# A change to a kernel

A Trainium2 kernel in raw Bass. Each change is traced through the code before it is run; then its result is given, and at the end why.

## The inputs

From the reference program:

~~~python
D_MODEL = 1024
BATCH = 1
SEQ = 256
DEPTH = 1
HEAD_DIM = 64
DIL_GROUPS = ((128, 1), (512, 4), (2048, 16))
N_DIL_GROUPS = 3
DIL_HEADS = 4
MOBA_HEADS = 8
MOBA_BLOCK = 256
MOBA_TOPK = 3
MOBA_Q_CHUNK = 16
N_SELF_HEADS = N_DIL_GROUPS * DIL_HEADS + MOBA_HEADS
REL_BUCKETS = 32
REL_MAX_DIST = 2048
N_MEM = 256
CROSS_HEADS = 4
CROSS_HEAD_DIM = 128
PEER_HEADS = 8
PEER_N_KEYS = 128
PEER_N_EXPERTS = PEER_N_KEYS * PEER_N_KEYS
PEER_KEY_DIM = 256
PEER_TOPK = 16
PEER_TOKEN_CHUNK = 128
RMS_EPS = 1e-6
NEG_INF = -1e30
DIL_WIDTH = N_DIL_GROUPS * 3 * DIL_HEADS * HEAD_DIM
MOBA_WIDTH = 3 * MOBA_HEADS * HEAD_DIM
GATE_WIDTH = 2 * D_MODEL
IN_COLS = DIL_WIDTH + MOBA_WIDTH + GATE_WIDTH
kernel_name = 'hybrid_dilated_moba_peer_layer'
_drawn_inputs = setup_inputs
def setup_inputs(seed: int = 0) -> dict:
    key = jax.random.key(seed)
    ks = jax.random.split(key, 20)
    f32 = jnp.float32
    D = D_MODEL
    def nrm(k, shape, scale):
        return jax.random.normal(k, shape, f32) * scale
    def gain(k, shape):
        return 1.0 + 0.05 * jax.random.normal(k, shape, f32)
    wa = DIL_HEADS * HEAD_DIM
    wb = MOBA_HEADS * HEAD_DIM
    wc = CROSS_HEADS * CROSS_HEAD_DIM
    return {
        'x': nrm(ks[0], (BATCH, SEQ, D), 1.0),
        'mem': nrm(ks[1], (BATCH, N_MEM, D), 1.0),
        'rel_bias': nrm(ks[2], (REL_BUCKETS, N_SELF_HEADS), 0.5),
        'g_mix': gain(ks[3], (DEPTH, D)),
        'w_in': nrm(ks[4], (DEPTH, D, IN_COLS), D ** -0.5),
        'b_gate': nrm(ks[5], (DEPTH, GATE_WIDTH), 0.02),
        'w_branch_a': nrm(ks[6], (DEPTH, wa, D), wa ** -0.5),
        'w_branch_b': nrm(ks[7], (DEPTH, wb, D), wb ** -0.5),
        'w_out': nrm(ks[8], (DEPTH, D, D), D ** -0.5),
        'g_cross': gain(ks[9], (DEPTH, D)),
        'g_mem': gain(ks[10], (DEPTH, D)),
        'w_q_cross': nrm(ks[11], (DEPTH, D, wc), D ** -0.5),
        'w_kv_cross': nrm(ks[12], (DEPTH, D, 2 * wc), D ** -0.5),
        'w_o_cross': nrm(ks[13], (DEPTH, wc, D), wc ** -0.5),
        'g_ffn': gain(ks[14], (DEPTH, D)),
        'w_q_peer': nrm(ks[15], (DEPTH, D, PEER_HEADS * PEER_KEY_DIM), D ** -0.5),
        'peer_sub_keys': nrm(ks[16], (DEPTH, 2, PEER_N_KEYS, PEER_KEY_DIM // 2), (PEER_KEY_DIM // 2) ** -0.5),
        'peer_u': nrm(ks[17], (DEPTH, PEER_N_EXPERTS, D), D ** -0.5),
        'peer_v': nrm(ks[18], (DEPTH, PEER_N_EXPERTS, D), 0.5),
        'g_final': gain(ks[19], (D,)),
    }
def setup_inputs(seed=0):
    import zlib
    import numpy as np
    out = dict(_drawn_inputs(seed))
    spreads = {}
    factors = {'b_gate': 5.849, 'g_cross': 2.932}
    for name, (base, spread) in spreads.items():
        noise = np.random.default_rng([zlib.crc32(name.encode()), seed]).standard_normal(out[name].shape)
        drawn = base * np.exp(spread * noise) if base else spread * noise
        out[name] = jnp.asarray(drawn.astype(out[name].dtype))
    for name, factor in factors.items():
        out[name] = (out[name] * factor).astype(out[name].dtype)
    return out
~~~

## The kernel

This version passes the check below. Parts that the changes do not touch are left out, as marked.

~~~python
from contextlib import ExitStack
import numpy as np
import concourse.bass as bass
from concourse import mybir
ALU = mybir.AluOpType
ACT = mybir.ActivationFunctionType
AX = mybir.AxisListType
F32 = mybir.dt.float32
F32R = mybir.dt.float32r
U32 = mybir.dt.uint32
P = 128
D = 1024
S = 256
TILES = S // P
CHUNKS = D // P
HEAD_DIM = 64
DIL_HEADS, DIL_GROUPS = 4, 3
MOBA_HEADS = 8
SELF_HEADS = DIL_HEADS * DIL_GROUPS + MOBA_HEADS
SOFTMAXES = DIL_HEADS + MOBA_HEADS
CROSS_HEADS, CROSS_DIM = 4, 128
# ... lines 22 to 27 stand in the diff
PAIRS = sum(n * w for _, n, w in PAIR_ROWS)
PANEL = 2048
PANELS = ([f"qkv{j}" for j in range(15)] + [f"gate{j}" for j in range(8)]
          + ["branch_a", "branch_b0", "branch_b1", "kv0", "kv1"] + [f"out{j}" for j in range(4)] + ["kv2", "kv3"]
          + [f"qcross{j}" for j in range(2)] + [f"ocross{j}" for j in range(2)]
# ... lines 33 to 44 stand in the diff
        return [g * DIL_HEADS + r for g in range(DIL_GROUPS)]
# ... lines 46 to 52 left out
def product_order():
    order = []
    def add(name, engine):
# ... lines 56 to 108 left out
PRODUCTS = product_order()
PLACE = {name: n for n, (name, _) in enumerate(PRODUCTS)}
TAKER = {name: "dve" if e == "both" else e for name, e in PRODUCTS}
def taken_count(name):
    return sum(1 for other, _ in PRODUCTS[:PLACE[name] + 1] if TAKER[other] == TAKER[name])
def high_count(name):
    return sum(1 for _, e in PRODUCTS[:PLACE[name] + 1] if e == "both")
# ... lines 116 to 141 stand in the diff
        neg_max = sb("neg_max", [P, SOFTMAXES, TILES])
# ... lines 143 to 150 left out
        meansq = sb("meansq", [P, 5, TILES])
# ... lines 152 to 177 stand in the diff
            if len(shape) == 1:
                return flat
            names = "abc"[:len(shape)]
            return flat.rearrange(f"p ({' '.join(names)}) -> p {' '.join(names)}",
                                  **{k: v for k, v in zip(names, shape)})
# ... lines 183 to 185 left out
        bias = part(7680, SELF_HEADS, S)
# ... lines 187 to 195 left out
        mem_rows = part(20480, TILES, D)
        qcT = part(0, CROSS_HEADS, S)
# ... lines 198 to 212 stand in the diff
        small_in = sem("small_in")
        x_loaded = [sem(f"x_loaded{t}") for t in range(TILES)]
        mem_loaded = sem("mem_loaded")
        panel_in = [sem(f"panel_in{i}") for i in range(RAW_RING)]
        w_hi_ready = sem("w_hi_ready")
        w_lo_ready = sem("w_lo_ready")
# ... lines 219 to 225 stand in the diff
        sumsq_ready = sem("sumsq_ready")
# ... lines 227 to 229 left out
        xn_ready = sem("xn_ready")
# ... lines 231 to 240 left out
        merged_ready = sem("merged_ready")
        c_max_ready = sem("c_max_ready")
        c_neg_ready = sem("c_neg_ready")
# ... lines 244 to 260 stand in the diff
            return ps[:, PLACE[name] % BANKS, :]
# ... lines 262 to 267 stand in the diff
            return gates[:, 2 * j:2 * j + 2, :]
        def merged(c):
            return gates[:, c:c + 2, :]
        def wait_apart(eng, semaphore, value):
            eng.wait_ge(semaphore, value)
            eng.nop(nofuse=True)
        block = ctx.enter_context(nc.Block())
        @block.sync
        def _(sp):
            def load_panel(n):
                if n >= RAW_RING:
                    sp.wait_ge(w_lo_ready, n - RAW_RING + 1)
                sp.dma_start(raw[:, n % RAW_RING, :], panels[n]).then_inc(panel_in[n % RAW_RING], 16)
            for t in range(TILES):
                sp.dma_start(x[:, t, :], x_in[0, t * P:(t + 1) * P, :]).then_inc(x_loaded[t], 16)
            sp.dma_start(ident[:], ident_in).then_inc(first_in, 16)
# ... lines 284 to 290 stand in the diff
            sp.dma_start(keys_rows, keys_in.rearrange("p k c -> k p c")).then_inc(small_in, 16)
            sp.dma_start(mem_rows, mem_in.rearrange("b (t p) d -> p (b t) d", p=P)).then_inc(mem_loaded, 16)
            for n, name in enumerate(PANELS):
# ... lines 294 to 296 left out
                if name == "qkv4":
                    sp.wait_ge(taken["dve"], taken_count("line"))
# ... lines 299 to 301 left out
                if name == "qkv7":
                    sp.wait_ge(line_out, 16)
# ... lines 304 to 317 stand in the diff
            def begin(name):
                n = PLACE[name]
                if n >= BANKS:
                    before = PRODUCTS[n - BANKS][0]
                    pe.wait_ge(taken[TAKER[before]], taken_count(before))
                return bank(name)
            def panel(name):
                n = PANELS.index(name)
                pe.wait_ge(w_lo_ready, n + 1)
                return w_hi[:, n % SPLIT_RING, :], w_lo[:, n % SPLIT_RING, :]
            def split_product(dst, stationary, moving, first, last):
                pe.matmul(dst, stationary[0], moving[0], start=first, stop=False)
                pe.matmul(dst, stationary[0], moving[1], start=False, stop=False)
                return pe.matmul(dst, stationary[1], moving[0], start=False, stop=last)
            def cut(pair, *index):
                return tuple(part[index] for part in pair)
# ... lines 334 to 451 left out
            for n in range(CROSS_HEADS + 1):
# ... lines 453 to 460 left out
                if n >= 1:
                    b = begin(f"cross_o{n - 1}")
                    all_taken(f"cross_probs_t{n - 1}")
                    for m in range(TILES):
                        mm = pe.matmul(b[:, 0:S], cV[:, m, (n - 1) * P:n * P],
                                       c_probsT[:, (n - 1) % 2, m * S:(m + 1) * S],
                                       start=(m == 0), stop=(m == TILES - 1))
                    mm.then_inc(product_ready, 1)
            all_taken(f"cross_o{CROSS_HEADS - 1}")
            for t in range(TILES):
                for j in range(2):
                    w = panel(f"ocross{j}")
                    b = begin(f"ocross{j}_{t}")
                    for k in range(CROSS_HEADS):
                        mm = split_product(b, cut(o, slice(None), k, slice(t * P, (t + 1) * P)),
                                           cut(w, slice(None), slice(k * 512, (k + 1) * 512)),
                                           k == 0, k == CROSS_HEADS - 1)
# ... lines 478 to 502 stand in the diff
                    for t in range(TILES):
                        for p in range(2):
                            mm = pe.matmul(b[:, (2 * t + p) * P:(2 * t + p + 1) * P],
# ... lines 506 to 519 stand in the diff
            def split_panel(n):
                act.wait_ge(panel_in[n % RAW_RING], 16 * (n // RAW_RING + 1))
                if n >= SPLIT_RING:
                    act.wait_ge(product_ready, PLACE[last_product_of_panel(PANELS[n - SPLIT_RING])] + 1)
                nc.scalar.copy(w_hi[:, n % SPLIT_RING, :], raw[:, n % RAW_RING, :]).then_inc(w_hi_ready, 1)
                split[0] += 1
            def pace(name):
                while split[0] <= min(PANELS.index(name) + 2, len(PANELS) - 1):
                    split_panel(split[0])
# ... lines 529 to 544 left out
            def load_sqrt_table():
                nc.scalar.activation(spare[:, 0:1], row_sum[:, 0, 0:1], ACT.Sqrt)
# ... lines 547 to 625 left out
            for h in range(CROSS_HEADS):
                b = take(f"cross_score{h}")
                act.wait_ge(c_neg_ready, h + 1)
                for t in range(TILES):
                    i = nc.scalar.activation(c_probs[:, h, t * S:(t + 1) * S], b[:, t * S:(t + 1) * S], ACT.Exp,
                                             bias=c_neg[:, h, t:t + 1], scale=CROSS_DIM ** -0.5,
                                             accum_out=c_sum[:, h, t:t + 1])
                took(i)
            load_sqrt_table()
            for h in range(CROSS_HEADS):
                b = take(f"cross_o{h}")
                nc.scalar.copy(o_hi[:, h, :], b[:, 0:S]).then_inc(high_ready, 1)
            for j in range(2):
                pace(f"ocross{j}")
            for t in range(TILES):
                act.wait_ge(taken["dve"], taken_count(f"ocross1_{t}"))
                nc.scalar.activation(y[:, t, :], x[:, t, :], ACT.Square,
# ... lines 643 to 687 stand in the diff
                dve.wait_ge(product_ready, PLACE[name] + 1)
                return bank(name)
            def took(instruction):
                instruction.then_inc(taken["dve"], 1)
            split = [0]
            def split_panel(n):
                dve.wait_ge(w_hi_ready, n + 1)
                nc.vector.tensor_tensor(w_lo[:, n % SPLIT_RING, :], raw[:, n % RAW_RING, :],
                                        w_hi[:, n % SPLIT_RING, :].bitcast(F32), ALU.subtract
                                        ).then_inc(w_lo_ready, 1)
                split[0] += 1
            def pace(name):
                while split[0] <= min(PANELS.index(name) + 2, len(PANELS) - 1):
                    split_panel(split[0])
# ... lines 702 to 816 left out
            for h in range(CROSS_HEADS + 2):
# ... lines 818 to 830 left out
                if h >= 2:
                    b = take(f"cross_o{h - 2}")
                    dve.wait_ge(high_ready, high_count(f"cross_o{h - 2}"))
# ... lines 834 to 837 left out
            for t in range(TILES):
                for j in range(2):
                    b = take(f"ocross{j}_{t}")
                    xs = x[:, t, j * 512:(j + 1) * 512]
# ... lines 842 to 863 stand in the diff
                nc.vector.match_replace(key_rest[:, 0, :], ranked[:, 0, 0, 0:8], key_cur[:, 0, :], -3e38)
                step(nc.vector.match_replace(key_rest[:, 1, :], ranked[:, 0, 1, 0:8], key_cur[:, 1, :], -3e38))
# ... lines 866 to 873 left out
                at = 0
                for row, rows, width in PAIR_ROWS:
# ... lines 876 to 879 left out
                    at += rows * width
# ... lines 881 to 949 stand in the diff
                nc.vector.tensor_scalar(meansq[:, n, t:t + 1], sumsq[:, n, t:t + 1], 1.0 / D, EPS, ALU.mult, ALU.add
                                        ).then_inc(meansq_ready, 1)
# ... lines 952 to 964 stand in the diff
                pool.wait_ge(taken["act"], taken_count(f"gate{j}"))
                g = gate_pair(j)
                nc.gpsimd.tensor_scalar(g, g, 0.5, 0.5, ALU.mult, ALU.add).then_inc(gates_ready, 1)
            for c in range(4):
                pool.wait_ge(taken["dve"], taken_count(f"branchB{c}"))
# ... lines 970 to 972 left out
            for c in range(4):
                pool.wait_ge(merged_hi, c + 1)
# ... lines 975 to 991 stand in the diff
        return copy(ckT[:, 2 * j:2 * j + 2, :].rearrange("p a b -> p (a b)"), b)
# ... lines 993 to 1014 left out
def shape_constants():
# ... lines 1016 to 1018 left out
    for at in range(LINE):
# ... lines 1020 to 1023 left out
        for head in range(SELF_HEADS):
            group = head // DIL_HEADS
# ... lines 1026 to 1036 stand in the diff
    a = {k: np.asarray(v) for k, v in inputs.items()}
    w_in = a["w_in"][0]
    kv = column_panels(a["w_kv_cross"][0])
    panels = np.ascontiguousarray(np.concatenate([
# ... lines 1041 to 1045 left out
    gain_cols = np.concatenate([a[g].reshape(-1, P).T for g in ("g_mem", "g_mix", "g_cross", "g_ffn", "b_gate")], axis=1)
# ... lines 1047 to 1055 stand in the diff
    nc = bacc.Bacc("TRN2", target_bir_lowering=False, num_devices=1)
# ... lines 1057 to 1062 left out
~~~

## The check

Each version is built for the chip and then run in the instruction-level simulator with its race detector on. The run must end, and the outputs must be finite and agree with the reference within bounds. A version can fail by a data race, a semaphore race, a deadlock, NaN or inf, wrong values, a read of memory that it has not written, or a refusal by the build. The simulator fills memory that was never written with NaN and refuses most reads of bytes that still belong to an earlier tile. The race detector takes semaphore waits and drains, with what follows from them, as order. Queue order serves between TensorE's matmuls and transposes, except in the row-tile case below; on another engine it does not order a compute instruction's write after an earlier compute instruction's read, whatever the distance. It also counts as data races, when nothing orders them, two engines on one PSUM bank and 32-partition quadrant, reads included; two matmuls from different row tiles of one tiling mode into one bank and quadrant; and two Pool instructions in which different Q7 cores both read or both write the same 16 partitions, the cores being counted from each operand's start partition. A wait on an engine's compute instruction covers its earlier compute instructions. Most reads of SBUF or PSUM bytes last written under another tensor's name are refused, padding included.

## Change 1, to the kernel above

~~~diff
--- before.py
+++ after.py
@@ -22,6 +22,7 @@
 PEER_HEADS, PEER_KEYS, TOPK = 8, 128, 16
 EPS = 1e-6
 MASKED = -1e30
+ROUNDER = 1.5 * 2.0 ** 23
 LINE = 383
 LINE_PAD = 384
 PAIR_ROWS = [(0, 1, 16), (1, 1, 8), (2, 1, 5), (3, 1, 4), (4, 1, 3), (5, 3, 2), (8, 8, 1)]
@@ -33,12 +34,9 @@
           + [f"qpeer{j}" for j in range(PEER_HEADS)])
 RAW_RING = 2
 SPLIT_RING = 3
-RING = 8
-GROUP = 2
-DIAGS = 4
-FIRST_UNIT = [[], [], [], [0], [1], [2], [3], [4], [5, 6, 7]]
-FIRST_SOFTMAX = 1
-SECOND_ROUTE = 5
+EXPERT_RING = 4
+EXPERT_PANELS = 2 * PEER_KEYS
+TOKENS = 4
 BANKS = 4
 def self_softmax_heads(r):
     if r < DIL_HEADS:
@@ -116,26 +114,21 @@
 def last_product_of_panel(panel):
     return {"branch_a": "branchA3", "branch_b0": "branchB1", "branch_b1": "branchB3",
             "ocross0": "ocross0_1", "ocross1": "ocross1_1"}.get(panel, panel)
-def build(nc, x_in, mem_in, rel_bias, panels, keys_in, experts, gain_cols, gain_rows, ident_in,
+def build(nc, x_in, mem_in, rel_bias, panels, keys_in, expert_panels, gain_cols, final_gain, ident_in,
           onehot_in, mask_in, iota_in, out):
     with ExitStack() as ctx:
-        def sb(name, shape, dt=F32):
-            return ctx.enter_context(nc.sbuf_tensor(name, shape, dt))
+        def sb(name, shape, dt=F32, scope=ctx):
+            return scope.enter_context(nc.sbuf_tensor(name, shape, dt))
         def sem(name):
             return ctx.enter_context(nc.semaphore(name))
         line_dram = nc.dram_tensor("line_scratch", [P, SELF_HEADS, LINE_PAD], F32)
-        x = sb("x", [P, TILES, D])
-        raw = sb("raw", [P, RAW_RING, PANEL])
-        w_hi = sb("w_hi", [P, SPLIT_RING, PANEL], F32R)
-        w_lo = sb("w_lo", [P, SPLIT_RING, PANEL], F32R)
         h_hi = sb("h_hi", [P, CHUNKS, S], F32R)
         h_lo = sb("h_lo", [P, CHUNKS, S], F32R)
-        o_hi = sb("o_hi", [P, CHUNKS, S], F32R)
-        o_lo = sb("o_lo", [P, CHUNKS, S], F32R)
         ident = sb("ident", [P, P])
         gains = sb("gains", [P, 48])
         half_b = sb("half_b", [P, 16])
-        iota = sb("iota", [P, PAIRS])
+        key_iota = sb("key_iota", [P, PEER_KEYS])
+        iota = key_iota[:, 0:PAIRS]
         keysT = sb("keysT", [P, 2, PEER_KEYS])
         qpT = sb("qpT", [P, 2, 2, S])
         work = sb("work", [P, TOPK * PAIRS])
@@ -152,26 +145,29 @@
         root = sb("root", [P, 5, TILES])
         rstd = sb("rstd", [P, 5, TILES])
         spare = sb("spare", [P, 1])
-        key_cur = sb("key_cur", [P, 2, PEER_KEYS])
-        key_rest = sb("key_rest", [P, 2, PEER_KEYS])
         ranked = sb("ranked", [P, 2, 2, TOPK])
         ranked_i = sb("ranked_i", [P, 2, TOPK], U32)
         pairs = sb("pairs", [P, 2, PAIRS])
         pairs_rest = sb("pairs_rest", [P, PAIRS])
+        unit_sum = sb("unit_sum", [P, TILES * PEER_HEADS])
+        unit_inv = sb("unit_inv", [P, TILES * PEER_HEADS])
+        near_key = sb("near_key", [P, 2, TOKENS])
         top = sb("top", [P, TOPK])
         top_at = sb("top_at", [P, TOPK], U32)
         top_atf = sb("top_atf", [P, TOPK])
-        expert_f = sb("expert_f", [P, TOPK])
-        expert = sb("expert", [P, 2, TOPK], U32)
-        neg_top = sb("neg_top", [P, 1])
-        top_exp = sb("top_exp", [P, TOPK])
-        top_sum = sb("top_sum", [P, 1])
-        top_inv = sb("top_inv", [P, 1])
-        gate = sb("gate", [P, TOPK])
-        dots = sb("dots", [P, TOPK])
-        acts = sb("acts", [P, TOPK])
-        diag = sb("diag", [P, DIAGS, P])
-        arena = sb("arena", [P, 22528])
+        with ExitStack() as front:
+            arena = sb("arena", [P, 22528], F32, front)
+            w_hi = sb("w_hi", [P, SPLIT_RING, PANEL], F32R, front)
+            w_lo = sb("w_lo", [P, SPLIT_RING, PANEL], F32R, front)
+            raw = sb("raw", [P, RAW_RING, PANEL], F32, front)
+            x = sb("x", [P, TILES, D], F32, front)
+            o_hi = sb("o_hi", [P, CHUNKS, S], F32R, front)
+            o_lo = sb("o_lo", [P, CHUNKS, S], F32R, front)
+        e_raw = sb("e_raw", [P, EXPERT_RING, D])
+        e_hi = sb("e_hi", [P, EXPERT_RING, D], F32R)
+        e_lo = sb("e_lo", [P, EXPERT_RING, D], F32R)
+        activity = sb("activity", [P, PEER_KEYS * S])
+        late = sb("late", [P, D])
         def part(at, *shape):
             n = int(np.prod(shape))
             flat = arena[:, at:at + n]
@@ -198,15 +194,25 @@
         c_probs = part(1024, CROSS_HEADS, TILES * S)
         c_probsT = part(3072, 2, TILES * S)
         cross_xn = part(5120, TILES, D)
-        ffn_xn = part(7168, TILES, D)
+        ffn_xn = part(14336, TILES, D)
         ckT = part(9216, CROSS_HEADS, S)
         cV = part(10240, TILES, CROSS_HEADS * CROSS_DIM)
         pick = work[:].rearrange("p (k c) -> p k c", k=TOPK)
-        ring = part(0, RING, 2 * D)
-        scores = arena[:, 16384:16384 + TILES * PEER_HEADS * 2 * PEER_KEYS]
-        h_rows = part(20480, TILES, D)
-        g_ffn_row = part(11264, D)
-        g_final_row = raw[:, (len(PANELS) - 2) % RAW_RING, 0:D]
+        query_space = qpT[:].rearrange("p a b c -> p (a b c)")
+        key_cur = query_space[:, 0:2 * PEER_KEYS].rearrange("p (a k) -> p a k", a=2)
+        key_rest = query_space[:, 2 * PEER_KEYS:4 * PEER_KEYS].rearrange("p (a k) -> p a k", a=2)
+        CHOSEN = TILES * PEER_HEADS * TOPK
+        chosen_score = query_space[:, 512:512 + CHOSEN]
+        chosen_expert = query_space[:, 768:768 + CHOSEN]
+        first_key = work[:, 0:S]
+        second_key = work[:, S:2 * S]
+        chosen_weight = work[:, 2 * S:3 * S]
+        first_onehot = query_space.rearrange("p (s t k) -> p s t k", s=2, t=TOKENS)
+        second_onehot = late[:].rearrange("p (s t k) -> p s t k", s=2, t=TOKENS)
+        LAST = PEER_KEYS - TILES * PEER_HEADS * 2 * PEER_KEYS // S
+        scores = activity[:, LAST * S:PEER_KEYS * S]
+        out_rows = activity[:, 0:TILES * D].rearrange("p (t c) -> p t c", t=TILES)
+        g_final_row = activity[:, TILES * D:(TILES + 1) * D]
         ps = ctx.enter_context(nc.psum_tensor("ps", [P, BANKS, 512], F32))
         y = ctx.enter_context(nc.psum_tensor("y", [P, TILES, D], F32))
         first_in = sem("first_in")
@@ -219,7 +225,6 @@
         high_ready = sem("high_ready")
         line_out = sem("line_out")
         bias_in = sem("bias_in")
-        rows_in = sem("rows_in")
         final_row_in = sem("final_row_in")
         product_ready = sem("product_ready")
         taken = {"act": sem("taken_act"), "dve": sem("taken_dve")}
@@ -244,17 +249,27 @@
         c_exp_ready = sem("c_exp_ready")
         c_inv_ready = sem("c_inv_ready")
         c_probs_ready = sem("c_probs_ready")
-        h_rows_ready = sem("h_rows_ready")
         route_step = sem("route_step")
-        top_ready = sem("top_ready")
-        top_exp_ready = sem("top_exp_ready")
-        gate_step = sem("gate_step")
-        experts_ready = sem("experts_ready")
-        slot_in = [sem(f"slot_in{i}") for i in range(RING)]
-        slot_free = sem("slot_free")
-        dots_ready = sem("dots_ready")
-        acts_ready = sem("acts_ready")
-        diag_ready = sem("diag_ready")
+        routed = sem("routed")
+        exps_ready = sem("exps_ready")
+        weight_step = sem("weight_step")
+        chosen_ready = sem("chosen_ready")
+        expert_in = [sem(f"expert_in{i}") for i in range(EXPERT_RING)]
+        expert_hi_ready = sem("expert_hi_ready")
+        expert_lo_ready = sem("expert_lo_ready")
+        hidden_done = sem("hidden_done")
+        hidden_taken = sem("hidden_taken")
+        chosen_turned = sem("chosen_turned")
+        chosen_step = sem("chosen_step")
+        first_onehot_ready = sem("first_onehot_ready")
+        near_key_ready = sem("near_key_ready")
+        second_onehot_ready = sem("second_onehot_ready")
+        weights_done = sem("weights_done")
+        weighted = sem("weighted")
+        active_hi_ready = sem("active_hi_ready")
+        active_lo_ready = sem("active_lo_ready")
+        mixed = sem("mixed")
+        tile_done = sem("tile_done")
         final_ready = sem("final_ready")
         out_done = sem("out_done")
         def bank(name):
@@ -262,6 +277,12 @@
         NORM = {"mix": 0, "mem": 1, "cross": 2, "ffn": 3, "final": 4}
         UNITS = TILES * PEER_HEADS
         SMALL = 5
+        TOKEN_GROUPS = S // TOKENS
+        ids_bank = len(PRODUCTS) % BANKS
+        def hidden_bank(r):
+            return ps[:, (len(PRODUCTS) + r) % BANKS, :]
+        def weights_bank(r):
+            return ps[:, (ids_bank + 1 + r) % BANKS, :]
         def gate_pair(j):
             if j in GATE_AFTER_SCORES.values():
                 return qpT[:, j, :, :]
@@ -284,7 +305,7 @@
             sp.dma_start(gains[:], gain_cols).then_inc(first_in, 16)
             load_panel(0)
             load_panel(1)
-            sp.dma_start(iota[:], iota_in).then_inc(small_in, 16)
+            sp.dma_start(key_iota[:], iota_in).then_inc(small_in, 16)
             sp.dma_start(rel_sb[0:rel_bias.shape[0]], rel_bias).then_inc(small_in, 16)
             sp.dma_start(onehot[0:rel_bias.shape[0]], onehot_in).then_inc(small_in, 16)
             sp.dma_start(line_mask[0:SELF_HEADS], mask_in).then_inc(small_in, 16)
@@ -304,14 +325,21 @@
                     sp.dma_start(bias, bass.AP(line_dram, P - 1, [[SELF_HEADS * LINE_PAD - 1, P],
                                                                   [LINE_PAD, SELF_HEADS], [1, S]])
                                  ).then_inc(bias_in, 16)
-                if name == "qcross0":
-                    sp.wait_ge(merged_ready, CHUNKS // 2)
-                    sp.dma_start(g_ffn_row, gain_rows[0:1].to_broadcast([P, D])).then_inc(rows_in, 16)
-            sp.wait_ge(w_lo_ready, len(PANELS) - 1)
-            sp.dma_start(g_final_row, gain_rows[1:2].to_broadcast([P, D])).then_inc(final_row_in, 16)
+            def load_expert_panel(n, r):
+                sp.dma_start(e_raw[:, r, :], expert_panels[bass.ds(n, 1)].rearrange("a p c -> p (a c)")
+                             ).then_inc(expert_in[r], 16)
+            sp.wait_ge(taken["dve"], taken_count(f"cross_o{CROSS_HEADS - 1}"))
+            for r in range(EXPERT_RING):
+                load_expert_panel(r, r)
+            with sp.Fori(1, EXPERT_PANELS // EXPERT_RING) as turn:
+                for r in range(EXPERT_RING):
+                    sp.wait_ge(expert_lo_ready, turn * EXPERT_RING + (r + 1 - EXPERT_RING))
+                    load_expert_panel(turn * EXPERT_RING + r, r)
+            sp.wait_ge(active_lo_ready, PEER_KEYS // 2)
+            sp.dma_start(g_final_row, final_gain.to_broadcast([P, D])).then_inc(final_row_in, 16)
             for t in range(TILES):
                 sp.wait_ge(final_ready, t + 1)
-                sp.dma_start(out[0, t * P:(t + 1) * P, :], x[:, t, :]).then_inc(out_done, 16)
+                sp.dma_start(out[0, t * P:(t + 1) * P, :], out_rows[:, t, :]).then_inc(out_done, 16)
             sp.wait_ge(out_done, 16 * TILES)
         @block.tensor
         def _(pe):
@@ -478,25 +506,15 @@
                     mm.then_inc(product_ready, 1)
             turn("ffn", ffn_xn)
             all_taken("turn_ffn3")
-            def use_group(u, t, g):
-                pe.wait_ge(diag_ready, u * (TOPK // GROUP) + (g + 1))
-                for s in range(g * GROUP, (g + 1) * GROUP):
-                    for half in range(2):
-                        at = D + half * 512
-                        mm = pe.matmul(y[:, t, half * 512:(half + 1) * 512], diag[:, s % DIAGS, :],
-                                       ring[:, s % RING, at:at + 512], start=False, stop=False,
-                                       skip_group_check=True)
-                    mm.then_inc(slot_free, 1)
             for n in range(PEER_HEADS + 1):
                 if n < PEER_HEADS:
                     channels_by_tokens(f"qpeer{n}", h)
                 if n == 0:
                     for t in range(TILES):
                         for half in range(2):
-                            mm = pe.matmul(y[:, t, half * 512:(half + 1) * 512], ident[:],
-                                           x[:, t, half * 512:(half + 1) * 512], start=True, stop=False,
-                                           skip_group_check=True)
-                    mm.then_inc(slot_free, RING)
+                            pe.matmul(y[:, t, half * 512:(half + 1) * 512], ident[:],
+                                      x[:, t, half * 512:(half + 1) * 512], start=True, stop=False,
+                                      skip_group_check=True)
                 if n >= 1:
                     b = begin(f"key_score{n - 1}")
                     all_taken(f"qpeer{n - 1}")
@@ -506,14 +524,65 @@
                                            qpT[:, (n - 1) % 2, p, t * P:(t + 1) * P], keysT[:, p, :],
                                            start=True, stop=True)
                     mm.then_inc(product_ready, 1)
-                for g in FIRST_UNIT[n]:
-                    use_group(0, 0, g)
-            with pe.Fori(1, PEER_HEADS) as u:
-                for g in range(TOPK // GROUP):
-                    use_group(u, 0, g)
-            with pe.Fori(PEER_HEADS, UNITS) as u:
-                for g in range(TOPK // GROUP):
-                    use_group(u, 1, g)
+            def hidden(n, r):
+                pe.wait_ge(expert_lo_ready, n + 1)
+                b = hidden_bank(r)[:, 0:S]
+                e = (e_hi[:, r % EXPERT_RING, :], e_lo[:, r % EXPERT_RING, :])
+                for k in range(CHUNKS):
+                    mm = split_product(b, cut(e, slice(None), slice(k * P, (k + 1) * P)),
+                                       cut(h, slice(None), k, slice(None)), k == 0, k == CHUNKS - 1)
+                mm.then_inc(hidden_done, 1)
+            for n in range(BANKS):
+                before = PRODUCTS[len(PRODUCTS) + n - BANKS][0]
+                pe.wait_ge(taken[TAKER[before]], taken_count(before))
+                hidden(n, n)
+            with pe.Fori(BANKS, PEER_KEYS, BANKS) as n:
+                for r in range(BANKS):
+                    pe.wait_ge(hidden_taken, n + (r + 1 - BANKS))
+                    hidden(n + r, r)
+            pe.wait_ge(hidden_taken, PEER_KEYS)
+            pe.wait_ge(chosen_ready, 1)
+            b = ps[:, ids_bank, :]
+            for i, rows in enumerate((chosen_expert, chosen_score)):
+                for t in range(TILES):
+                    mm = pe.transpose(b[:, i * S + t * P:i * S + (t + 1) * P], rows[:, t * P:(t + 1) * P], ident[:])
+            mm.then_inc(chosen_turned, 1)
+            def weights(g, r):
+                pe.wait_ge(first_onehot_ready, g + 1)
+                pe.wait_ge(second_onehot_ready, g + 1)
+                b = weights_bank(r)
+                for k in range(TOKENS):
+                    mm = pe.matmul(b[:, k * P:(k + 1) * P], first_onehot[:, r % 2, k, :],
+                                   second_onehot[:, r % 2, k, :], start=True, stop=True)
+                mm.then_inc(weights_done, 1)
+            for g in range(BANKS):
+                weights(g, g)
+            with pe.Fori(BANKS, TOKEN_GROUPS, BANKS) as g:
+                for r in range(BANKS):
+                    pe.wait_ge(weighted, g + (r + 1 - BANKS))
+                    weights(g + r, r)
+            def mix(n, r, last=False):
+                pe.wait_ge(expert_lo_ready, n + (PEER_KEYS + 1))
+                pe.wait_ge(active_lo_ready, n + 1)
+                a = (h_hi[:, r, :], h_lo[:, r, :])
+                e = (e_hi[:, r % EXPERT_RING, :], e_lo[:, r % EXPERT_RING, :])
+                for t in range(TILES):
+                    for half in range(2):
+                        at = half * 512
+                        stationary = cut(a, slice(None), slice(t * P, (t + 1) * P))
+                        moving = cut(e, slice(None), slice(at, at + 512))
+                        for i, m in ((0, 0), (0, 1), (1, 0)):
+                            mm = pe.matmul(y[:, t, at:at + 512], stationary[i], moving[m], start=False, stop=False,
+                                           skip_group_check=True)
+                    if last:
+                        mm.then_inc(tile_done, 1)
+                if not last:
+                    mm.then_inc(mixed, 1)
+            with pe.Fori(0, PEER_KEYS - CHUNKS, CHUNKS) as n:
+                for r in range(CHUNKS):
+                    mix(n + r, r)
+            for r in range(CHUNKS):
+                mix(PEER_KEYS - CHUNKS + r, r, r == CHUNKS - 1)
         @block.scalar
         def _(act):
             split = [0]
@@ -643,45 +712,59 @@
                                      accum_out=sumsq[:, NORM["ffn"], t:t + 1]).then_inc(sumsq_ready, 1)
             roots("ffn")
             turned("ffn", h_hi, 3 * CHUNKS)
-            def expert_softmax(n):
-                act.wait_ge(top_ready, n)
-                nc.scalar.activation(top_exp[:], top[:], ACT.Exp, bias=neg_top[:, 0:1],
-                                     accum_out=top_sum[:, 0:1]).then_inc(top_exp_ready, 1)
-            def gelu(u, g):
-                act.wait_ge(dots_ready, u * (TOPK // GROUP) + (g + 1))
-                nc.scalar.activation(acts[:, g * GROUP:(g + 1) * GROUP], dots[:, g * GROUP:(g + 1) * GROUP],
-                                     ACT.Gelu).then_inc(acts_ready, 1)
-            by_unit = scores.rearrange("p (t h k) -> p t h k", t=TILES, h=PEER_HEADS)
+            def expert_high(n, r):
+                act.wait_ge(expert_in[r], n * (16 // EXPERT_RING) + 16)
+                nc.scalar.copy(e_hi[:, r, :], e_raw[:, r, :]).then_inc(expert_hi_ready, 1)
             for h in range(PEER_HEADS + 1):
                 if h < PEER_HEADS:
                     pace(f"qpeer{h}")
                     b = take(f"qpeer{h}")
                     took(nc.scalar.copy(qpT[:, h % 2, :, :].rearrange("p a b -> p (a b)"), b))
+                if h == PEER_HEADS - 1:
+                    for r in range(EXPERT_RING // 2):
+                        expert_high(0, r)
                 if h >= 1:
                     b = take(f"key_score{h - 1}")
+                    by_unit = scores.rearrange("p (t h k) -> p t h k", t=TILES, h=PEER_HEADS)
                     took(nc.scalar.copy(by_unit[:, :, h - 1, :], b.rearrange("p (t k) -> p t k", t=TILES)))
-                if h == FIRST_SOFTMAX:
-                    expert_softmax(1)
-                if h == PEER_HEADS:
-                    expert_softmax(2)
-                for g in FIRST_UNIT[h]:
-                    gelu(0, g)
-            with act.Fori(1, UNITS - 1) as u:
-                expert_softmax(u + 2)
-                for g in range(TOPK // GROUP):
-                    gelu(u, g)
+            for r in range(EXPERT_RING // 2, EXPERT_RING):
+                expert_high(0, r)
+            def gelus(n):
+                for r in range(EXPERT_RING):
+                    act.wait_ge(hidden_done, n + (r + 1))
+                    nc.scalar.activation(activity[:, bass.ds(n * S + r * S, S)], hidden_bank(r)[:, 0:S],
+                                         ACT.Gelu).then_inc(hidden_taken, 1)
+                    expert_high(n + EXPERT_RING, r)
+            with act.Fori(0, LAST // EXPERT_RING) as turn:
+                gelus(turn * EXPERT_RING)
+            act.wait_ge(routed, UNITS)
+            nc.scalar.activation(chosen_score, chosen_score, ACT.Exp).then_inc(exps_ready, 1)
+            with act.Fori(LAST // EXPERT_RING, PEER_KEYS // EXPERT_RING) as turn:
+                gelus(turn * EXPERT_RING)
+            def active_high(n, r):
+                nc.scalar.copy(h_hi[:, r, :], activity[:, bass.ds(n * S, S)]).then_inc(active_hi_ready, 1)
+            act.wait_ge(weighted, TOKEN_GROUPS)
+            for r in range(EXPERT_RING):
+                active_high(r, r)
+            def after_mix(n, r):
+                act.wait_ge(mixed, n + (r + 1))
+                expert_high(n + (PEER_KEYS + EXPERT_RING + r // EXPERT_RING * EXPERT_RING), r % EXPERT_RING)
+                active_high(n + (r + EXPERT_RING), (r + EXPERT_RING) % CHUNKS)
+            with act.Fori(0, PEER_KEYS // CHUNKS - 1) as turn:
+                for r in range(CHUNKS):
+                    after_mix(turn * CHUNKS, r)
+            for r in range(EXPERT_RING):
+                after_mix(PEER_KEYS - CHUNKS, r)
+            load_sqrt_table()
             def final_squares(t):
-                nc.scalar.activation(x[:, t, :], y[:, t, :], ACT.Square,
+                act.wait_ge(tile_done, t + 1)
+                nc.scalar.activation(late[:], y[:, t, :], ACT.Square,
                                      accum_out=sumsq[:, NORM["final"], t:t + 1]).then_inc(sumsq_ready, 1)
                 act.wait_ge(meansq_ready, NORM["final"] + t + 1)
                 nc.scalar.activation(root[:, NORM["final"], t:t + 1], meansq[:, NORM["final"], t:t + 1],
                                      ACT.Sqrt).then_inc(root_ready, 1)
-            act.wait_ge(slot_free, RING + PEER_HEADS * TOPK)
-            final_squares(0)
-            for g in range(TOPK // GROUP):
-                gelu(UNITS - 1, g)
-            act.wait_ge(slot_free, RING + UNITS * TOPK)
-            final_squares(1)
+            for t in range(TILES):
+                final_squares(t)
         @block.vector
         def _(dve):
             def take(name):
@@ -842,22 +925,15 @@
                     took(nc.vector.tensor_tensor(xs, xs, b, ALU.add))
             normalise("ffn", x, ffn_xn)
             turned("ffn", h_hi, h_lo, 3 * CHUNKS)
-            dve.wait_ge(rows_in, 16)
-            dve.wait_ge(xn_ready, NORM["ffn"] + 1)
-            for t in range(TILES):
-                i = nc.vector.tensor_tensor(h_rows[:, t, :], ffn_xn[:, t, :], g_ffn_row, ALU.mult)
-            i.then_inc(h_rows_ready, 1)
             STEPS = 14
-            def route(u, first_head_scores=None):
+            def route(u):
                 base = u * STEPS
                 k = [0]
                 def step(instruction):
                     k[0] += 1
                     instruction.then_inc(route_step, 1)
                     wait_apart(dve, route_step, base + k[0])
-                if first_head_scores is not None:
-                    dve.wait_ge(taken["act"], first_head_scores)
-                step(nc.vector.tensor_copy(key_cur[:].rearrange("p a b -> p (a b)"),
+                step(nc.vector.tensor_copy(key_cur.rearrange("p a b -> p (a b)"),
                                            scores[:, bass.ds(u * 2 * PEER_KEYS, 2 * PEER_KEYS)]))
                 nc.vector.max(ranked[:, 0, 0, 0:8], key_cur[:, 0, :])
                 step(nc.vector.max(ranked[:, 0, 1, 0:8], key_cur[:, 1, :]))
@@ -881,69 +957,91 @@
                 step(i)
                 step(nc.vector.max(top[:, 0:8], pairs[:, 0, :]))
                 step(nc.vector.match_replace(pairs_rest[:], top[:, 0:8], pairs[:, 0, :], -3e38))
-                nc.vector.max(top[:, 8:16], pairs_rest[:])
-                step(nc.vector.tensor_scalar(neg_top[:], top[:, 0:1], -1.0, None, ALU.mult))
+                step(nc.vector.max(top[:, 8:16], pairs_rest[:]))
+                nc.vector.tensor_scalar(chosen_score[:, bass.ds(u * TOPK, TOPK)], top[:], top[:, 0:1], None,
+                                        ALU.subtract)
                 nc.vector.max_index(top_at[:, 0:8], top[:, 0:8], pairs[:, 0, :])
-                nc.vector.max_index(top_at[:, 8:16], top[:, 8:16], pairs_rest[:]).then_inc(top_ready, 1)
-                wait_apart(dve, top_ready, u + 1)
+                step(nc.vector.max_index(top_at[:, 8:16], top[:, 8:16], pairs_rest[:]))
                 step(nc.vector.tensor_copy(top_atf[:], top_at[:]))
                 step(nc.vector.tensor_tensor(pick[:], top_atf[:].unsqueeze(2).to_broadcast([P, TOPK, PAIRS]),
-                                             iota[:].unsqueeze(1).to_broadcast([P, TOPK, PAIRS]), ALU.is_equal))
+                                             iota.unsqueeze(1).to_broadcast([P, TOPK, PAIRS]), ALU.is_equal))
                 step(nc.vector.tensor_tensor(pick[:], pick[:],
                                              pairs[:, 1, :].unsqueeze(1).to_broadcast([P, TOPK, PAIRS]), ALU.mult))
-                step(nc.vector.tensor_reduce(expert_f[:], pick[:], AX.X, ALU.add))
-                flat = expert[:].rearrange("p a b -> p (a b)")
-                nc.vector.tensor_copy(flat[:, bass.ds((u % 2) * TOPK, TOPK)], expert_f[:]).then_inc(experts_ready, 1)
-                return k[0]
-            def gate_weights(u):
-                dve.wait_ge(top_exp_ready, u + 1)
-                nc.vector.reciprocal(top_inv[:], top_sum[:]).then_inc(gate_step, 1)
-                dve.wait_ge(gate_step, u * 2 + 1)
-                nc.vector.tensor_scalar(gate[:], top_exp[:], top_inv[:, 0:1], None, ALU.mult).then_inc(gate_step, 1)
-                dve.wait_ge(gate_step, u * 2 + 2)
-            def weights_diag(u, g):
-                dve.wait_ge(acts_ready, u * (TOPK // GROUP) + (g + 1))
-                dve.wait_ge(slot_free, u * TOPK + (RING + GROUP * (g + 1) - DIAGS))
-                for s in range(g * GROUP, (g + 1) * GROUP):
-                    i = nc.vector.tensor_scalar(diag[:, s % DIAGS, :], ident[:], acts[:, s:s + 1],
-                                                gate[:, s:s + 1], ALU.mult, ALU.mult)
-                i.then_inc(diag_ready, 1)
-            def dot(u, t, s):
-                dve.wait_ge(slot_in[s % RING], u * (16 * TOPK // RING) + 16 * (s // RING + 1))
-                row = ring[:, s % RING, 0:D]
-                i = nc.vector.tensor_tensor_reduce(row, row, h_rows[:, t, :], 1.0, 0.0, ALU.mult, ALU.add,
-                                                   dots[:, s:s + 1])
-                if s % GROUP == GROUP - 1:
-                    i.then_inc(dots_ready, 1)
-            def use_unit(u, t):
-                for s in range(TOPK):
-                    dot(u, t, s)
-                    if s % GROUP == 0 and s > 0:
-                        weights_diag(u, s // GROUP - 1)
-                weights_diag(u, TOPK // GROUP - 1)
-            dve.wait_ge(h_rows_ready, 1)
-            for h in range(PEER_HEADS + 1):
-                if h < PEER_HEADS:
-                    pace(f"qpeer{h}")
-                if h == FIRST_SOFTMAX:
-                    steps = route(0, taken_count("key_score0"))
-                    assert steps == STEPS
-                    gate_weights(0)
-                if h == SECOND_ROUTE:
-                    route(1, taken_count("key_score1"))
-                for g in FIRST_UNIT[h]:
-                    for s in range(g * GROUP, (g + 1) * GROUP):
-                        dot(0, 0, s)
-                    weights_diag(0, g)
+                nc.vector.tensor_reduce(chosen_expert[:, bass.ds(u * TOPK, TOPK)], pick[:], AX.X, ALU.add
+                                        ).then_inc(routed, 1)
+                dve.wait_ge(routed, u + 1)
+                assert k[0] == STEPS
+            for h in range(PEER_HEADS):
+                pace(f"qpeer{h}")
             dve.wait_ge(taken["act"], taken_count(f"key_score{PEER_HEADS - 1}"))
-            with dve.Fori(1, PEER_HEADS) as u:
-                gate_weights(u)
-                route(u + 1)
-                use_unit(u, 0)
-            with dve.Fori(PEER_HEADS, UNITS - 1) as u:
-                gate_weights(u)
-                route(u + 1)
-                use_unit(u, 1)
+            with dve.Fori(0, UNITS) as u:
+                route(u)
+            dve.wait_ge(exps_ready, 1)
+            by_unit = chosen_score.rearrange("p (u k) -> p u k", u=UNITS)
+            nc.vector.tensor_reduce(unit_sum[:], by_unit, AX.X, ALU.add).then_inc(weight_step, 1)
+            dve.wait_ge(weight_step, 1)
+            nc.vector.reciprocal(unit_inv[:], unit_sum[:]).then_inc(weight_step, 1)
+            dve.wait_ge(weight_step, 2)
+            nc.vector.tensor_tensor(by_unit, by_unit, unit_inv[:].unsqueeze(2).to_broadcast([P, UNITS, TOPK]),
+                                    ALU.mult).then_inc(chosen_ready, 1)
+            dve.wait_ge(chosen_turned, 1)
+            numbers = ps[:, ids_bank, 0:S]
+            nc.vector.tensor_copy(chosen_weight, ps[:, ids_bank, S:2 * S])
+            nc.vector.tensor_scalar(second_key, numbers, 1.0 / PEER_KEYS, -0.5 + 0.5 / PEER_KEYS, ALU.mult, ALU.add
+                                    ).then_inc(chosen_step, 1)
+            dve.wait_ge(chosen_step, 1)
+            nc.vector.tensor_scalar(second_key, second_key, ROUNDER, None, ALU.add).then_inc(chosen_step, 1)
+            dve.wait_ge(chosen_step, 2)
+            nc.vector.tensor_scalar(first_key, second_key, -ROUNDER, None, ALU.add).then_inc(chosen_step, 1)
+            dve.wait_ge(chosen_step, 3)
+            nc.vector.scalar_tensor_tensor(second_key, first_key, -float(PEER_KEYS), numbers, ALU.mult, ALU.add
+                                           ).then_inc(chosen_step, 1)
+            dve.wait_ge(chosen_step, 4)
+            def onehot_first(g, r):
+                for k in range(TOKENS):
+                    at = bass.ds(g * TOKENS + k, 1)
+                    i = nc.vector.tensor_scalar(first_onehot[:, r % 2, k, :], key_iota[:], first_key[:, at],
+                                                chosen_weight[:, at], ALU.is_equal, ALU.mult)
+                i.then_inc(first_onehot_ready, 1)
+            by_token = activity[:].rearrange("p (k t) -> p t k", t=S)
+            def multiply(g, r):
+                dve.wait_ge(weights_done, g + 1)
+                a = by_token[:, bass.ds(g * TOKENS, TOKENS), :]
+                nc.vector.tensor_tensor(a, a, weights_bank(r).rearrange("p (t k) -> p t k", t=TOKENS), ALU.mult
+                                        ).then_inc(weighted, 1)
+            dve.wait_ge(hidden_taken, PEER_KEYS)
+            onehot_first(0, 0)
+            onehot_first(1, 1)
+            multiply(0, 0)
+            with dve.Fori(0, TOKEN_GROUPS // BANKS - 1) as turn:
+                g = turn * BANKS + 1
+                for r in range(BANKS):
+                    dve.wait_ge(weights_done, g + r)
+                    onehot_first(g + (r + 1), r)
+                    multiply(g + r, r + 1)
+            for g in range(TOKEN_GROUPS - BANKS + 1, TOKEN_GROUPS):
+                if g + 1 < TOKEN_GROUPS:
+                    dve.wait_ge(weights_done, g)
+                    onehot_first(g + 1, g + 1)
+                multiply(g, g)
+            def active_low(n, r):
+                dve.wait_ge(active_hi_ready, n + 1)
+                nc.vector.tensor_tensor(h_lo[:, r, :], activity[:, bass.ds(n * S, S)], h_hi[:, r, :].bitcast(F32),
+                                        ALU.subtract).then_inc(active_lo_ready, 1)
+            dve.wait_ge(weighted, TOKEN_GROUPS)
+            for r in range(EXPERT_RING):
+                active_low(r, r)
+            def split_low(n, r):
+                dve.wait_ge(expert_hi_ready, n + (PEER_KEYS + EXPERT_RING + r + 1))
+                nc.vector.tensor_tensor(e_lo[:, r % EXPERT_RING, :], e_raw[:, r % EXPERT_RING, :],
+                                        e_hi[:, r % EXPERT_RING, :].bitcast(F32), ALU.subtract
+                                        ).then_inc(expert_lo_ready, 1)
+                active_low(n + (r + EXPERT_RING), (r + EXPERT_RING) % CHUNKS)
+            with dve.Fori(0, PEER_KEYS // CHUNKS - 1) as turn:
+                for r in range(CHUNKS):
+                    split_low(turn * CHUNKS, r)
+            for r in range(EXPERT_RING):
+                split_low(PEER_KEYS - CHUNKS, r)
             def finish(t):
                 n = NORM["final"]
                 dve.wait_ge(sumsq_ready, TILES * n + t + 1)
@@ -952,13 +1050,11 @@
                 dve.wait_ge(root_ready, n + t + 1)
                 nc.vector.reciprocal(rstd[:, n, t:t + 1], root[:, n, t:t + 1]).then_inc(rstd_ready, 1)
                 dve.wait_ge(rstd_ready, n + t + 1)
-                nc.vector.scalar_tensor_tensor(x[:, t, :], y[:, t, :], rstd[:, n, t:t + 1], g_final_row,
+                nc.vector.scalar_tensor_tensor(out_rows[:, t, :], y[:, t, :], rstd[:, n, t:t + 1], g_final_row,
                                                ALU.mult, ALU.mult).then_inc(final_ready, 1)
-            gate_weights(UNITS - 1)
             dve.wait_ge(final_row_in, 16)
-            finish(0)
-            use_unit(UNITS - 1, TILES - 1)
-            finish(1)
+            for t in range(TILES):
+                finish(t)
         @block.gpsimd
         def _(pool):
             for j in range(8):
@@ -975,17 +1071,29 @@
                 nc.gpsimd.tensor_tensor(o_lo[:, 2 * c:2 * c + 2, :], merged(2 * c),
                                         o_hi[:, 2 * c:2 * c + 2, :].bitcast(F32), ALU.subtract
                                         ).then_inc(merged_ready, 1)
-            def gather(u, parity):
-                pool.wait_ge(experts_ready, u + 1)
-                for s in range(TOPK):
-                    wait_apart(pool, slot_free, u * TOPK + (s + 1))
-                    nc.gpsimd.indirect_dma_start(
-                        out=ring[:, s % RING, :], out_offset=None, in_=experts,
-                        in_offset=bass.IndirectOffsetOnAxis(ap=expert[:, parity, s:s + 1], axis=0),
-                    ).then_inc(slot_in[s % RING], 16)
-            with pool.Fori(0, UNITS, 2) as u:
-                gather(u, 0)
-                gather(u + 1, 1)
+            def expert_low(n, r):
+                pool.wait_ge(expert_hi_ready, n + 1)
+                nc.gpsimd.tensor_tensor(e_lo[:, r, :], e_raw[:, r, :], e_hi[:, r, :].bitcast(F32), ALU.subtract
+                                        ).then_inc(expert_lo_ready, 1)
+            with pool.Fori(0, PEER_KEYS + EXPERT_RING, EXPERT_RING) as n:
+                for r in range(EXPERT_RING):
+                    expert_low(n + r, r)
+            def onehot_second(g, r):
+                nc.gpsimd.tensor_copy(near_key[:, r, :], second_key[:, bass.ds(g * TOKENS, TOKENS)]
+                                      ).then_inc(near_key_ready, 1)
+                wait_apart(pool, near_key_ready, g + 1)
+                for k in range(TOKENS):
+                    i = nc.gpsimd.tensor_scalar(second_onehot[:, r, k, :], key_iota[:], near_key[:, r, k:k + 1],
+                                                None, ALU.is_equal)
+                i.then_inc(second_onehot_ready, 1)
+            pool.wait_ge(chosen_step, 4)
+            for r in range(2):
+                onehot_second(r, r)
+            with pool.Fori(1, TOKEN_GROUPS // 2) as turn:
+                g = turn * 2
+                for r in range(2):
+                    pool.wait_ge(weights_done, g + (r - 1))
+                    onehot_second(g + r, r)
 VALUE_PANELS = {2, 5, 8, 13, 14}
 def copy_kv(copy, j, b, ckT, cV):
     if j < 2:
@@ -1026,11 +1134,15 @@
             seen = (dist <= 128, dist % 4 == 0, dist % 16 == 0)[group] if group < DIL_GROUPS else True
             if seen:
                 mask[head, at] = 0.0
-    iota = np.broadcast_to(np.arange(PAIRS, dtype=np.float32), (P, PAIRS)).copy()
+    iota = np.broadcast_to(np.arange(PEER_KEYS, dtype=np.float32), (P, PEER_KEYS)).copy()
     return np.eye(P, dtype=np.float32), onehot, mask, iota
 def column_panels(w, width=256):
     k, n = w.shape
     return w.reshape(k // P, P, n // width, width).transpose(2, 1, 0, 3).reshape(n // width, P, k // P * width)
+def expert_panels(u, v):
+    u = u.reshape(PEER_KEYS, PEER_KEYS, CHUNKS, P).transpose(1, 3, 2, 0).reshape(PEER_KEYS, P, D)
+    v = v.reshape(PEER_KEYS, PEER_KEYS, D).transpose(1, 0, 2)
+    return np.concatenate([u, v])
 def kernel(**inputs):
     import concourse.bacc as bacc
     from concourse.bass_utils import run_bass_kernel_spmd
@@ -1047,9 +1159,9 @@
     ident, onehot, mask, iota = shape_constants()
     arrays = {
         "x": a["x"], "mem": a["mem"], "rel_bias": a["rel_bias"], "panels": panels, "keys": a["peer_sub_keys"][0],
-        "experts": np.concatenate([a["peer_u"][0], a["peer_v"][0]], axis=1),
+        "expert_panels": expert_panels(a["peer_u"][0], a["peer_v"][0]),
         "gain_cols": np.ascontiguousarray(gain_cols),
-        "gain_rows": np.stack([a["g_ffn"][0], a["g_final"]]),
+        "final_gain": a["g_final"].reshape(1, D),
         "ident": ident, "onehot": onehot, "mask": mask, "iota": iota,
     }
     arrays = {f"in_{k}": np.ascontiguousarray(v) for k, v in arrays.items()}
~~~

### Trace

1. The diff in order:
- Constants: `EXPERT_RING` 4, `EXPERT_PANELS` 256, `TOKENS` 4 and `ROUNDER` replace the gather ring.
- SBUF: seven tensors move into `front`, which closes. `e_raw`, `e_hi`, `e_lo`, `activity` and `late` follow. `key_cur`, `key_rest` and the chosen lists become views of `qpT`; `ffn_xn` moves to 14336.
- Semaphores: the gather set goes; expert, hidden, one-hot, weight and mix sets arrive.
- SP: 256 expert panels through four slots, a later gain row, and output from `activity`.
- PE: `hidden`, two transposed lists, `weights`, `mix`.
- ACT: `expert_high`, `gelus`, `active_high`, `after_mix`.
- DVE: `route` for all units, key decoding, `onehot_first`, `multiply`, `active_low`, `split_low`.
- Pool: `expert_low`, `onehot_second`. Host: `expert_panels`, `final_gain`.

2. Space. Front: 90112+24576+24576+16384+8192+8192+8192 = 180224 B. Late set: 3×16384+131072+4096 = 184320 B. The printed tensors outside it: h pair 16384, ident 512, gains 192, half_b 64, key_iota 512, keysT 1024, qpT 4096, work 3200, ranked to top_atf with the unit sums 1336; together 27320. Total 211640 B. The same tensors before: 211628 B. Growth is 12 B unpadded; rounding to 32 B makes it shrink, because three one-word tensors left. The trn2 figure is 224−16, about 208 KiB, leaving about 1,200 B. The printed small ones outside the sum (neg_max 96, meansq, root and rstd 40 each, spare 4) fit easily; some declarations are left out.

3. Overlap, in words. Old: arena 0–22528, w_hi to 28672, w_lo to 34816, raw to 38912, x to 40960, o_hi to 43008, o_lo to 45056. New: e_raw 0–4096, e_hi to 8192, e_lo to 12288, activity to 45056, late to 46080. `e_raw` is loaded after `taken_count("cross_o3")`. It covers qcT, c_probs and c_probsT (3072–4096), whose last reader is the PE product that DVE took. e_hi covers cross_xn (5120–7168), turned long before ACT writes at h=7. e_lo covers ckT and cV; Pool waits on `expert_hi_ready`, behind qpeer7. `ffn_xn` 14336–16384 lies clear of e_*, in activity rows 8–15. Gelu row 8 needs `hidden_done` 9, after the ffn transposes on PE.

4. `scores`: LAST = 128−16 = 112, so words 40960–45056, exactly o_hi and o_lo. ACT writes them after key_score0, behind all ocross products. Gelu row 112 would overwrite them; `act.wait_ge(routed, UNITS)` stands before turn 28. The rows over raw and x are written after PE passed qpeer7 and the identity product reading x. Each new name is written before it is read.

5. Expert ring. Panel 4 (turn 1, r 0) waits `expert_lo_ready` 1; panel 131 waits 128; panel 255 waits 252. `expert_in[r]` waits 16 for panel 0, 4·4+16 = 32 for panel 4. ACT overwrites e_hi of panel n after `hidden_done` for n−4; Pool's e_lo write follows that through `expert_hi_ready`. Hidden n=4 waits `hidden_taken` 1, n=127 waits 124. The first four wait for the last four products' takers.

6. Can DVE's increments of `expert_lo_ready` meet a wait meant for Pool's? Pool gives 1–132, DVE 133–256. Pool runs all its `expert_low` before `onehot_second`. DVE passes `weights_done` 64, which needs `second_onehot_ready` 64, and a wait on an engine's compute instruction covers its earlier compute instructions. DVE's increments therefore come after all 132. Closed.

7. Route. Steps: the neg_top step becomes the step on the second max, the second max_index gains a step, and the final reduce loses one: 14 stays and the assert holds. The unstepped chosen_score write and first max_index are covered by the next step's wait. key_cur rewrites in unit u+1 follow `dve.wait_ge(routed, u + 1)`. qpT is free, since key_score7 was taken.

8. Numbers. For id = 128a+b, id/128 − 0.5 + 1/256 lies from a−0.4961 to a+0.4961; adding and removing 1.5·2^23 in separate fp32 writes gives a, and id−128a gives b. Scores minus top, then Exp, the sum of 16, the reciprocal and the product are the softmax. In the u panels, `transpose(1, 3, 2, 0)` gives [k2][d][chunk, k1]; hidden output is [k1, token], and v panel k2 is [k1, D]. The one-hot product sums 128 head slots into [k1, k2] per token, so repeated experts add. `by_token` has the same [t, k] order.

9. PSUM. `ids_bank` equals hidden bank 0, free after `hidden_taken` 128. Weights r=0,1,2 use the other banks; r=3 returns to ids_bank after `first_onehot_ready` 4, behind DVE's `chosen_step` 4. The transposes accumulate nothing. The four token products in one bank each start afresh; the Trainium skill says starting clears bits, not data, so the columns survive. y holds the identity product in four banks, never restarted. `scalar_tensor_tensor` has one PSUM input, within the VectorE rule.

10. One-hots. DVE loop turn 0: G=1..4, wait `weights_done` G, write slot (G+1)%2 = r%2, last read by group G−1. Turn 14 ends at G=60; the tail makes 62 and 63 and multiplies 61–63. `multiply(G, r+1)` uses bank index G%4. PE group 4 waits weighted 1. Pool group 2 waits `weights_done` 1: group 0's products, and so Pool's own reads of near_key slot 0, are done. Slot 1 of first_onehot covers the chosen lists, read by transposes before `chosen_turned`. No cycle: prologue groups 0 and 1 start the chain.

11. Do neighbouring `multiply` instructions race? They write tokens 4g..4g+3 at stride 256 words, so their spans interleave but no byte is shared. They are unordered, hence a detector working on spans would complain; by bytes there is nothing. Closed by the index arithmetic.

12. Is the DVE scalar `first_key[:, at]` at a register offset legal? It is a [P, 1] fp32 pointer operand in SBUF. Pool copies into near_key instead, so the two engines are treated differently. The Trainium skill does not say whether the builder takes a register-held scalar address; this stays a small risk.

13. Mix. Panel 128+n sits in slot n%4, active row n in h slot n%8. after_mix(0,0) waits mixed 1, then writes panel 132 slot 0 and row 4 slot 4; r=7 writes panel 139 slot 3 and row 11 slot 3, after mix 7. The tail writes panels 252–255 and rows 124–127, waiting at most mixed 124. DVE waits `expert_hi_ready` 133 for panel 132. h_hi is first overwritten after weighted 64, behind all hidden products.

14. End. The gain row goes to activity rows 8–11 after `active_lo_ready` 64; out_rows are rows 0–7, read long before. `tile_done` 1 lets ACT read y tile 0 while PE writes tile 1 in other banks. The second write of late follows `meansq_ready`, which answers the first Square. `small_in` keeps its count; Pool's key_iota read follows DVE's `chosen_step`, and DVE read iota earlier.

15. No fault found. The riskiest new access is the reuse of front bytes by activity, with the shared `expert_lo_ready` next. The waits traced in steps 3 and 4 and Pool's program order behind `second_onehot_ready` close them. What remains is the builder's view of dynamic scalar operands and about 1 KiB of space. The forecast is a pass.

Verdict before the run: it passes the check (chance of passing: 77 in 100).

### Result

The version passed the check.

## Why change 1 passed

A near version was refused by the build:

~~~text
AssertionError: tensor_tensor on nc.gpsimd: is_equal with in0 dt.float32, in1 dt.float32 and out dt.float32 has no Pool-engine datapath: with a floating-point out the Pool engine runs only pow, or add, subtract and mult on floating-point inputs (neuron-cc: NCC_IBIR766 "the Pool engine only supports pow/add/subtract/mult for float TensorTensor", or NCC_IXCG966 / NCC_IXCG083 when in0 is a 32- or 64-bit integer); use nc.vector.tensor_tensor
  line 1167, in kernel: build(nc, *args, out)
  line 1056, in build: @block.gpsimd
  line 1086, in _: onehot_second(r, r)
  line 1081, in onehot_second: nc.gpsimd.tensor_tensor(second_onehot[:, r, :, :], keys,
~~~

From that version to this one:

~~~diff
--- before.py
+++ after.py
@@ -152,4 +152,5 @@
         unit_sum = sb("unit_sum", [P, TILES * PEER_HEADS])
         unit_inv = sb("unit_inv", [P, TILES * PEER_HEADS])
+        near_key = sb("near_key", [P, 2, TOKENS])
         top = sb("top", [P, TOPK])
         top_at = sb("top_at", [P, TOPK], U32)
@@ -262,4 +263,5 @@
         chosen_step = sem("chosen_step")
         first_onehot_ready = sem("first_onehot_ready")
+        near_key_ready = sem("near_key_ready")
         second_onehot_ready = sem("second_onehot_ready")
         weights_done = sem("weights_done")
@@ -1078,8 +1080,11 @@
                     expert_low(n + r, r)
             def onehot_second(g, r):
-                keys = second_key[:, bass.ds(g * TOKENS, TOKENS)].unsqueeze(2).to_broadcast([P, TOKENS, PEER_KEYS])
-                nc.gpsimd.tensor_tensor(second_onehot[:, r, :, :], keys,
-                                        key_iota[:].unsqueeze(1).to_broadcast([P, TOKENS, PEER_KEYS]), ALU.is_equal
-                                        ).then_inc(second_onehot_ready, 1)
+                nc.gpsimd.tensor_copy(near_key[:, r, :], second_key[:, bass.ds(g * TOKENS, TOKENS)]
+                                      ).then_inc(near_key_ready, 1)
+                wait_apart(pool, near_key_ready, g + 1)
+                for k in range(TOKENS):
+                    i = nc.gpsimd.tensor_scalar(second_onehot[:, r, k, :], key_iota[:], near_key[:, r, k:k + 1],
+                                                None, ALU.is_equal)
+                i.then_inc(second_onehot_ready, 1)
             pool.wait_ge(chosen_step, 4)
             for r in range(2):
~~~

The easiest place to break was the equality comparison on Pool, in `onehot_second`. The near version built its one-hot with a single `nc.gpsimd.tensor_tensor(... ALU.is_equal)` on float32 operands. The build refused it at that call, stating that with a floating-point output Pool's TensorTensor has only pow, add, subtract and mult. The deciding rule comes from the message.

This version compares with `nc.gpsimd.tensor_scalar(second_onehot[:, r, k, :], key_iota[:], near_key[:, r, k:k + 1], None, ALU.is_equal)`. The build accepts that form, so the refusal does not extend to it.

The new form needs a per-partition scalar. `near_key` supplies it at fixed offsets, and `wait_apart(pool, near_key_ready, g + 1)` orders the copy before the comparisons. For group 2, `pool.wait_ge(weights_done, g + (r - 1))` waits for 1. Group 0's products followed its `second_onehot_ready`, so Pool's reads of near_key slot 0 are also over.

Elsewhere, `act.wait_ge(routed, UNITS)` keeps gelu row 112 off `scores`. Whether the tensor_scalar could take its scalar straight from `second_key` at a register offset on Pool was not run. The simulator's pass settles nothing about the chip.

The trace in hindsight. The forecast was right. The recount gives 211640 B against 211628 B before, 132 plus 124 increments of `expert_lo_ready`, and 14 route steps. Steps 3, 4, 6 and 10 carried the pass by closing the reused bytes, the shared semaphore and the one-hot slots. The gap is operand legality: no step asked whether Pool can run `is_equal` on float32, the point on which the near version was refused. Step 12 noted the copy into `near_key` only as a difference in scalar addressing. The result settles its doubt about `first_key[:, at]` on DVE, and the space doubt of step 2, which rested partly on left-out declarations.

To carry over. When a comparison is placed on Pool, check the operation, the dtypes and the instruction form together: the build refused float32 `is_equal` as tensor_tensor and accepted it as tensor_scalar. If the new form needs a copied scalar, check the wait after the copy and the one before its slot is reused.
